# A change to a kernel

A Trainium2 kernel in Tile for eight cores. Each change is traced through the code before it is run; then its result is given, and at the end why.

## The inputs

From the reference program:

~~~python
D_MODEL = 1024
BATCH = 1
SEQ = 256
DEPTH = 2
MIX_WIDTH = D_MODEL
GMLP_WIDTH = MIX_WIDTH // 2
N_GMLP_HEADS = 8
GMLP_HEAD_DIM = GMLP_WIDTH // N_GMLP_HEADS
CHUNK = 128
DIFF_WIDTH = MIX_WIDTH - GMLP_WIDTH
N_DIFF_HEADS = 4
DIFF_V_DIM = DIFF_WIDTH // N_DIFF_HEADS
DIFF_HEAD_DIM = DIFF_V_DIM // 2
BLOCK_Q = 128
IN_WIDTH = 2 * GMLP_WIDTH + 3 * DIFF_WIDTH
D_FF = ((8 * D_MODEL // 3 + 127) // 128) * 128
N_EXPERTS = 8
TOP_K = 2
D_FF_EXPERT = D_FF
N_DENSE = (DEPTH + 1) // 2
N_MOE = DEPTH // 2
N_MOD = 6
EPS = 1e-6
kernel_name = "hybrid_gmlp_diffattn_moe_adaln"
_drawn_inputs = setup_float32
def setup_float32(seed: int = 0) -> dict:
    key = jax.random.key(0)
    ks = jax.random.split(key, 32)
    f32 = jnp.float32
    nrm = lambda k, shape, s: jax.random.normal(k, shape, f32) * s
    D = D_MODEL
    return {
        "x": nrm(ks[0], (BATCH, SEQ, D), 1.0),
        "c": nrm(ks[1], (BATCH, D), 1.0),
        "w_ada": nrm(ks[2], (DEPTH, D, N_MOD * D), 0.5 * D ** -0.5),
        "b_ada": nrm(ks[3], (DEPTH, N_MOD * D), 0.02),
        "norm1_g": 1.0 + nrm(ks[4], (DEPTH, D), 0.02),
        "norm2_g": 1.0 + nrm(ks[5], (DEPTH, D), 0.02),
        "w_in": nrm(ks[6], (DEPTH, D, IN_WIDTH), D ** -0.5),
        "w_out": nrm(ks[7], (DEPTH, MIX_WIDTH, D), MIX_WIDTH ** -0.5),
        "gmlp_vnorm_g": 1.0 + nrm(ks[8], (DEPTH, GMLP_WIDTH), 0.02),
        "gmlp_ws": nrm(ks[9], (DEPTH, N_GMLP_HEADS, CHUNK, CHUNK), CHUNK ** -0.5),
        "gmlp_bs": 1.0 + nrm(ks[10], (DEPTH, N_GMLP_HEADS, CHUNK), 0.1),
        "lam_q1": nrm(ks[11], (DEPTH, DIFF_HEAD_DIM), 0.1),
        "lam_k1": nrm(ks[12], (DEPTH, DIFF_HEAD_DIM), 0.1),
        "lam_q2": nrm(ks[13], (DEPTH, DIFF_HEAD_DIM), 0.1),
        "lam_k2": nrm(ks[14], (DEPTH, DIFF_HEAD_DIM), 0.1),
        "diff_subln_g": 1.0 + nrm(ks[15], (DEPTH, DIFF_V_DIM), 0.02),
        "ffn_w_gate": nrm(ks[16], (N_DENSE, D, D_FF), D ** -0.5),
        "ffn_w_up": nrm(ks[17], (N_DENSE, D, D_FF), D ** -0.5),
        "ffn_w_down": nrm(ks[18], (N_DENSE, D_FF, D), D_FF ** -0.5),
        "w_router": nrm(ks[19], (N_MOE, D, N_EXPERTS), D ** -0.5),
        "moe_w_gate": nrm(ks[20], (N_MOE, N_EXPERTS, D, D_FF_EXPERT), D ** -0.5),
        "moe_w_up": nrm(ks[21], (N_MOE, N_EXPERTS, D, D_FF_EXPERT), D ** -0.5),
        "moe_w_down": nrm(ks[22], (N_MOE, N_EXPERTS, D_FF_EXPERT, D), D_FF_EXPERT ** -0.5),
        "final_g": 1.0 + nrm(ks[23], (D,), 0.02),
    }
def setup_float32(seed=0):
    import zlib
    import numpy as np
    out = dict(_drawn_inputs(seed))
    spreads = {}
    factors = {'norm1_g': 7.039,
     'norm2_g': 3.762,
     'gmlp_vnorm_g': 8.0,
     'lam_q1': 4.446,
     'lam_k1': 4.929,
     'lam_q2': 6.103,
     'lam_k2': 5.383,
     'diff_subln_g': 25.076,
     'final_g': 8.525}
    for name, (base, spread) in spreads.items():
        noise = np.random.default_rng([zlib.crc32(name.encode()), seed]).standard_normal(out[name].shape)
        drawn = base * np.exp(spread * noise) if base else spread * noise
        out[name] = __import__('jax').numpy.asarray(drawn.astype(out[name].dtype))
    for name, factor in factors.items():
        out[name] = (out[name] * factor).astype(out[name].dtype)
    return out
def setup_inputs():
    return {k: jnp.asarray(v).astype(jnp.bfloat16) for k, v in setup_float32(0).items()}
~~~

## The kernel

This version passes the check below. Parts that the changes do not touch are left out, as marked.

~~~python
import math
from concourse import bass, mybir
F32 = mybir.dt.float32
F16 = mybir.dt.float16
BF = mybir.dt.bfloat16
I32 = mybir.dt.int32
ACT = mybir.ActivationFunctionType
ALU = mybir.AluOpType
AX = mybir.AxisListType
ALLC = ("core_a", "core_b", "hbm")
G = [list(range(8))]
EPS = 1e-6
XS = 1.0 / 16.0
HS = 1.0 / 16.0
GC = 2.0 * 0.7978845608028654 * 0.044715
CAP = 96
NF = 22
# ... lines 18 to 34 left out
def kernel(tc, ins, outs):
    nc = tc.nc
    V, S, PE, GP, SY = nc.vector, nc.scalar, nc.tensor, nc.gpsimd, nc.sync
    with tc.sbuf_pool(name="sb", bufs=1) as sb, tc.psum_pool(name="ps", bufs=8) as pp:
        S.preload_act_table_set("natural_log_exp_and_others")
        def T(shape, dt, name, tag=None, bufs=None):
            return sb.tile(shape, dt, name=name, tag=tag or name, bufs=bufs or 1)
        def PS(shape=(128, 512), dt=F32):
            return pp.tile(list(shape), dt, name="ps", tag="ps")
        def group(dsts, n):
            return tc.collective(replica_groups=G, shared_outs=[d for d in dsts], sems=n)
        def bcast(cc, i, dst, src, pattern="R p f -> S p R f"):
            return cc, cc.sems[i], cc.remote_dma_broadcast_einops(dst, src, remote_sem=cc.sems[i], repeat=pattern), dst
        def a2a(cc, i, dst, src, pattern="R p S f -> S p R f"):
            return cc, cc.sems[i], cc.remote_dma_broadcast_einops(dst, src, remote_sem=cc.sems[i], rearrange=pattern), dst
        def arrive(h):
            cc, sem, inc, dst = h
            cc.wait_inc(sem, inc, acquire=[dst])
# ... lines 53 to 59 stand in the diff
            issued.append(d)
            return d
        spid = SY.partition_id()
        c_sb = T([128, 8], BF, "c_sb")
        SY.dma_start(out=c_sb[:], in_=ins["c"][0, :].rearrange("(p j) -> p j", j=8))
        vecs = T([64, 128], BF, "vecs")
        S.dma_start(out=vecs[32:44, :], in_=ins["b_ada"][:, :].rearrange("l (k p) -> (l k) p", p=128))
        S.dma_start(out=vecs[0:16, :], in_=ins["norm1_g"][:, :].rearrange("l (k p) -> (l k) p", p=128))
        x_nat = T([128, 2, 1024], BF, "x_nat", "hid1")
        S.dma_start(out=x_nat[:], in_=ins["x"][0].rearrange("(t p) d -> p t d", p=128))
        S.dma_start(out=vecs[16:32, :], in_=ins["norm2_g"][:, :].rearrange("l (k p) -> (l k) p", p=128))
        S.dma_start(out=vecs[44:46, :], in_=ins["diff_subln_g"][:, :])
        S.dma_start(out=vecs[46:48, 0:64], in_=ins["gmlp_vnorm_g"][:, :])
        ws = T([128, 2, 128], BF, "ws")
        lamv = T([128, 4, 2, 64], BF, "lamv", "qT")
        bsB = T([64, 2, 128], BF, "bsB")
        wr = T([128, 8], BF, "wr")
# ... lines 77 to 88 stand in the diff
            bulk(win[l][:, :, 384:512], wv[:, :, bass.ds((spid // 2) * 128 + 1536, 128)])
            bulk(win[l][:, :, 256:384], wv[:, :, bass.ds((spid // 2) * 128 + 1024, 128)])
            bulk(win[l][:, :, 64:128], wv[:, :, bass.ds(spid * 64 + 512, 64)])
# ... lines 92 to 102 stand in the diff
        mg = T([128, 8, NF * 128], BF, "mg")
# ... lines 104 to 127 stand in the diff
        V.memset(eps_c[:], EPS)
        ident_f = T([128, 128], F32, "ident_f")
        GP.memset(ident_f[:], 0.0)
        GP.affine_select(out=ident_f[:], in_=ident_f[:], compare_op=ALU.not_equal, fill=1.0, base=0, pattern=[[-1, 128]], channel_multiplier=1)
        ident_b = T([128, 128], BF, "ident_b")
        V.tensor_copy(ident_b[:], ident_f[:])
        ident_h = T([128, 128], F16, "ident_h")
        V.tensor_copy(ident_h[:], ident_f[:])
        ones_b = T([128, 128], BF, "ones_b")
        V.memset(ones_b[:], 1.0)
        upper = T([128, 128], BF, "upper")
        GP.memset(upper[:], 1.0)
        GP.affine_select(out=upper[:], in_=upper[:], compare_op=ALU.is_ge, fill=0.0, base=0, pattern=[[1, 128]], channel_multiplier=-1)
        iota_i = T([128, 3 * CAP], I32, "iota_i", "sq")
# ... lines 142 to 148 stand in the diff
        maskb = T([128, 256], BF, "maskb")
        V.tensor_copy(maskb[:], band[:, bass.ds((1 - vpid % 2) * 128, 256)])
        ones8 = T([64, 128], F32, "ones8")
# ... lines 152 to 157 stand in the diff
        V.tensor_scalar(out=vT[:, 0:32], in0=ps[:, 0:32], scalar1=XS, scalar2=None, op0=ALU.mult)
        V.tensor_copy(vT[:, 32:46], ps[:, 32:46])
        V.tensor_copy(vT[0:64, 46:48], ps[0:64, 46:48])
        lam_init = [0.8 - 0.6 * math.exp(-0.3 * l) for l in range(2)]
        def sigmoid_neg(out, in_, scale=1.0, bias=None):
            if bias is None:
                S.activation(out, in_, ACT.Exp, scale=scale)
            else:
                S.activation(out, in_, ACT.Exp, scale=scale, bias=bias)
            S.activation(out, out, ACT.Ln, bias=1.0)
            S.activation(out, out, ACT.Exp, scale=-1.0)
        def rs_of(out, ssq, n, eps):
            p = out.shape[0]
            S.activation(out, ssq, ACT.Ln, scale=1.0 / n, bias=eps[0:p, :])
            S.activation(out, out, ACT.Exp, scale=-0.5)
        sc0 = T([128, 8], F32, "sc0")
        V.tensor_scalar(out=sc0[:], in0=c_sb[:], scalar1=-40.0, scalar2=None, op0=ALU.max)
# ... lines 175 to 191 stand in the diff
            g2 = T([128, 8], F32, f"gs2_{l}")
            V.scalar_tensor_tensor(out=g2[:], in0=mf[:, 32:40], scalar=1.0, in1=vT[:, 16 + 8 * l : 24 + 8 * l], op0=ALU.add, op1=ALU.mult)
            h1 = T([128, 8], F16, f"shh1_{l}")
            V.tensor_copy(h1[:], mf[:, 0:8])
            h2 = T([128, 8], F16, f"shh2_{l}")
            V.tensor_copy(h2[:], mf[:, 24:32])
            ow = T([128, 5], F32, f"own{l}")
            V.tensor_copy(ow[:, 0:1], mf[:, bass.ds(vpid + 16, 1)])
            V.tensor_copy(ow[:, 1:2], mf[:, bass.ds(vpid + 40, 1)])
            V.tensor_copy(ow[:, 2:3], g1[:, bass.ds(vpid, 1)])
            V.tensor_copy(ow[:, 3:4], g2[:, bass.ds(vpid, 1)])
            V.tensor_copy(ow[:, 4:5], mf[:, bass.ds(vpid + 24, 1)])
# ... lines 204 to 209 stand in the diff
        xT = T([128, 8, 256], BF, "xT", "recv")
        ssq0 = T([128, 2], F32, "ssq0")
        sqj = T([128, 1024], F32, "sqj", "part")
        for t in range(2):
# ... lines 214 to 220 stand in the diff
        rsP = T([128, 2], F32, "rsP")
        rsB = T([128, 256], F32, "rsB")
        rs_of(rsP[:], ssq0[:], NX, eps_x)
        ps = PS((128, 256))
        for t in range(2):
            diag = T([128, 128], F32, "diag", bufs=2)
# ... lines 227 to 236 stand in the diff
        GP.tensor_tensor(out=lp[:, 1], in0=lamv[:, 2], in1=lamv[:, 3], op=ALU.mult)
        ls = T([128, 2, 2], F32, "ls")
        V.tensor_reduce(out=ls[:], in_=lp[:], axis=AX.X, op=ALU.add)
        le = T([128, 2, 2], F32, "le")
        S.activation(le[:], ls[:], ACT.Exp)
        nlam = T([128, 2], F32, "nlam")
        V.tensor_tensor(out=nlam[:], in0=le[:, 1], in1=le[:, 0], op=ALU.subtract)
        for l in range(2):
            V.tensor_scalar(out=nlam[:, l : l + 1], in0=nlam[:, l : l + 1], scalar1=-lam_init[l], scalar2=None, op0=ALU.add)
            V.tensor_scalar(out=vT[:, 44 + l : 45 + l], in0=vT[:, 44 + l : 45 + l], scalar1=1.0 - lam_init[l], scalar2=None, op0=ALU.mult)
        wsT = T([128, 2, 128], BF, "wsT")
        for l in range(2):
            ps = PS((128, 128), BF)
# ... lines 250 to 338 stand in the diff
                va = T([64, 2, 128], F32, "va")
                V.scalar_tensor_tensor(
                    out=va[:], in0=vmp[0:64, :].rearrange("p (c t) -> p c t", c=2), scalar=vT[0:64, 46 + l : 47 + l],
# ... lines 342 to 350 stand in the diff
                for m in range(2):
                    for t in range(2):
                        PE.transpose(tp[:, m, t, :], pe[:, m, t * 128 : (t + 1) * 128], ident_h[:])
                    (S.copy if m == 0 else V.tensor_copy)(pT[:, m], tp[:, m])
                    for t in range(2):
                        PE.matmul(op[:, m, :], pT[:, m, t, :], vb[:, t, :], start=t == 0, stop=t == 1)
                V.reciprocal(Z[:], Z[:])
# ... lines 358 to 360 left out
                oo = T([128, 128], F32, "oo")
# ... lines 362 to 366 left out
                V.tensor_scalar(out=on[:], in0=oo[:], scalar1=oss[:], scalar2=None, op0=ALU.mult)
                tp = PS((128, 128), F16)
                PE.transpose(tp[:], on[:], ident_h[:])
                pb = T([128, 128], F16, "pb")
                V.tensor_scalar(out=pb[:], in0=tp[:], scalar1=vT[:, 44 + l : 45 + l], scalar2=None, op0=ALU.mult)
                hb = bcast(cc, 1, evb[:], pb[:])
                arrive(ha)
# ... lines 374 to 388 stand in the diff
            ps = PS((8, 256))
            PE.matmul(ps[:], ones_f[:, 0:8], sq[:], start=True, stop=True)
            V.tensor_copy(st[:, 0:256], ps[:])
            if router:
                xf = T([128, 256], F32, "xf", "u1")
                V.tensor_scalar(out=xf[:], in0=x_own[:], scalar1=own[1][:, 3:4], scalar2=None, op0=ALU.mult)
                ps = PS((8, 260))
                PE.matmul(ps[:, 0:256], wrf[:], xf[:], start=True, stop=True)
# ... lines 397 to 450 stand in the diff
            for i, w in enumerate((fg, fu)):
# ... lines 452 to 493 stand in the diff
        with group([stg[:], xn[:]], 2) as cc:
            n = stats(True)
            h0 = bcast(cc, 0, stg[:, 0:n], st[:, 0:n], "R e t -> S (R e) t")
            ps = PS((128, 256))
            for t in range(2):
                PE.matmul(ps[:, t * 128 : (t + 1) * 128], x_own[:, t * 128 : (t + 1) * 128], dg[:], start=True, stop=True)
            hn = T([128, 256], F16, "hi")
            S.copy(hn[:], ps[:])
            h1 = bcast(cc, 1, xn[:], hn[:])
# ... lines 503 to 508 left out
        ps = PS((128, 8))
        PE.matmul(ps[:], sth[:], sel8[:], start=True, stop=True)
        V.tensor_copy(lgb[:], ps[:])
        ps = PS((128, 2, 8))
# ... lines 513 to 516 left out
        lo = T([128, 2, 2], F32, "lo")
# ... lines 518 to 521 left out
        V.tensor_tensor(out=mask[:], in0=lg[:, :, bass.ds(vpid, 1)].rearrange("p t o -> p (t o)"), in1=m8[:, :, 1], op=ALU.is_ge)
# ... lines 523 to 531 left out
        V.tensor_tensor(out=posm[:], in0=pos[:, 0:2], in1=mask[:], op=ALU.mult)
        cnt = T([1, 1], I32, "cnt")
        V.tensor_copy(cnt[:], pos[0:1, 2:3])
        V.tensor_tensor(out=lo[:, :, 0], in0=lg[:, :, bass.ds(vpid, 1)].rearrange("p t o -> p (t o)"), in1=m8[:, :, 0], op=ALU.subtract)
        V.tensor_tensor(out=lo[:, :, 1], in0=m8[:, :, 1], in1=m8[:, :, 0], op=ALU.subtract)
        S.activation(lo[:], lo[:], ACT.Exp)
        gate = T([128, 2], F32, "gate")
        V.tensor_scalar(out=gate[:], in0=lo[:, :, 1], scalar1=1.0, scalar2=None, op0=ALU.add)
# ... lines 540 to 546 stand in the diff
            Pg = T([128, 2, CAP], F16, "Pg")
            for t in range(2):
                V.tensor_scalar(out=Pr[:, t, :], in0=slots, scalar1=posm[:, t : t + 1], scalar2=rsP[:, t : t + 1], op0=ALU.is_equal, op1=ALU.mult)
            hs = T([128, 8, CAP], F16, "hs")
            for k0 in range(0, 8, 4):
                ps = PS((128, 4, CAP))
# ... lines 553 to 558 left out
            PgT = T([CAP, 256], F16, "PgT")
# ... lines 560 to 562 left out
            V.tensor_copy(PgT[:], ps[0:CAP, :])
            hid = T([128, NF, CAP], F16, "hid", "hid1")
            for f in range(0, NF, 2):
                ps = PS((128, 2, 2, CAP))
                for j in range(2):
                    for i, w in enumerate((mg, mu)):
# ... lines 569 to 578 stand in the diff
                    PE.matmul(od[h][0:CAP, :], hid[:, ft, :], mdf(ft)[:, h * 512 : (h + 1) * 512], start=ft == 0, stop=ft == NF - 1)
# ... lines 580 to 627 stand in the diff
~~~

## The check

Each version is built for the chip and then run in the instruction-level simulator with its race detector on. The run must end, and the outputs must be finite and agree with the reference within bounds. A version can fail by a data race, a semaphore race, a deadlock, NaN or inf, wrong values, a read of memory that it has not written, or a refusal by the build. The simulator fills memory that was never written with NaN and refuses most reads of bytes that still belong to an earlier tile. Tile gives a tile its slot at its first write; tiles of one tag take their slots in the order in which the code first writes them, while other ready work may be reordered; a deadlock over slots is found when the kernel is built.

## Change 1, to the kernel above

~~~diff
--- before.py
+++ after.py
@@ -53,7 +53,7 @@
         def dep(a, b):
             tc.add_manual_dep(a.ins, b.ins.name, mybir.DependencyInfo(mybir.DependencyClass.Sync, mybir.DependencyReason.DATA), reason="order")
         issued = []
-        def bulk(out, in_, back=2):
+        def bulk(out, in_, back=3):
             d = SY.dma_start(out=out, in_=in_)
             if len(issued) >= back:
                 dep(d, issued[-back])
@@ -77,12 +77,13 @@
         fgB = T([128, 128], BF, "fgB")
         wada = [None, None]
         win = [None, None]
-        woa, wob = [None, None], [None, None]
+        wo = [None, None]
         def load_ada(l):
             wada[l] = T([128, 8, 768], BF, f"wada{l}", "wada")
             src = ins["w_ada"][l].rearrange("(p j) f -> p j f", j=8)
             for h in range(2):
-                bulk(wada[l][:, 4 * h : 4 * h + 4], src[:, 4 * h : 4 * h + 4])
+                sl = slice(384 * h, 384 * h + 384)
+                bulk(wada[l][:, :, sl], src[:, :, sl])
         def load_in(l):
             win[l] = T([128, 8, 512], BF, f"win{l}", "win")
             wv = ins["w_in"][l].rearrange("(k p) f -> p k f", p=128)
@@ -92,11 +93,9 @@
             bulk(win[l][:, :, 128:256], wv[:, :, bass.ds((spid // 2) * 128 + 2048, 128)])
             bulk(win[l][:, :, 0:64], wv[:, :, bass.ds(spid * 64, 64)])
         def load_out(l):
-            woa[l] = T([128, 8, 128], BF, f"woa{l}", "woa")
-            wob[l] = T([128, 4, 128], BF, f"wob{l}", "wob")
-            GP.memset(woa[l][64:128, :, :], 0.0)
-            bulk(woa[l][0:64], ins["w_out"][l, 0:512].rearrange("(h p) f -> p h f", p=64))
-            bulk(wob[l][:], ins["w_out"][l, 512:1024].rearrange("(h p) f -> p h f", p=128))
+            wo[l] = (T([64, 8, 128], BF, f"woa{l}", "woa"), T([128, 4, 128], BF, f"wob{l}", "wob"))
+            bulk(wo[l][0][:], ins["w_out"][l, 0:512].rearrange("(h p) f -> p h f", p=64))
+            bulk(wo[l][1][:], ins["w_out"][l, 512:1024].rearrange("(h p) f -> p h f", p=128))
         fgu = T([128, 2, 8, 352], BF, "fgu")
         fg, fu = fgu[:, 0], fgu[:, 1]
         fd = T([128, 3, 1024], BF, "fd")
@@ -104,24 +103,18 @@
         mu = T([128, 8, NF * 128], BF, "mu")
         def load_gu(f):
             sl = slice(f * 256, f * 256 + 256)
-            bulk(mg[:, :, sl], ins["moe_w_gate"][0, 0].rearrange("(k p) f -> p k f", p=128)[:, :, sl])
-            bulk(mu[:, :, sl], ins["moe_w_up"][0, 0].rearrange("(k p) f -> p k f", p=128)[:, :, sl])
+            for dst, n in ((mg, "moe_w_gate"), (mu, "moe_w_up")):
+                for k in (0, 4):
+                    bulk(dst[:, k : k + 4, sl], ins[n][0, 0].rearrange("(k p) f -> p k f", p=128)[:, k : k + 4, sl])
         load_ada(0)
-        GP.dma_start(out=ws[:], in_=ins["gmlp_ws"][:, 0].rearrange("l t s -> t l s"))
-        for i, n in enumerate(("lam_q1", "lam_k1", "lam_q2", "lam_k2")):
-            GP.dma_start(out=lamv[:, i], in_=ins[n][:, :].unsqueeze(0).broadcast_to([128, 2, 64]))
-        GP.dma_start(out=bsB[:], in_=ins["gmlp_bs"][:, 0, :].unsqueeze(0).broadcast_to([64, 2, 128]))
-        GP.dma_start(out=wr[:], in_=ins["w_router"][0])
-        GP.dma_start(out=fgB[:], in_=ins["final_g"][:].unsqueeze(0).broadcast_to([128, 128]))
         load_in(0)
         load_out(0)
         for d, n in ((fg, "ffn_w_gate"), (fu, "ffn_w_up")):
-            bulk(d, ins[n][0].rearrange("(k p) f -> p k f", p=128))
+            for k in (0, 4):
+                bulk(d[:, k : k + 4], ins[n][0].rearrange("(k p) f -> p k f", p=128)[:, k : k + 4])
         bulk(fd[:, 0:2], ins["ffn_w_down"][0, 0:256].rearrange("(k p) f -> p k f", p=128))
         bulk(fd[0:96, 2], ins["ffn_w_down"][0, 256:352])
-        GU_AT = 0
-        for f in range(3):
-            load_gu(f)
+        load_ada(1)
         ones_f = T([128, 128], F32, "ones_f")
         V.memset(ones_f[:], 1.0)
         eps_c = T([128, 1], F32, "eps_c")
@@ -142,7 +135,7 @@
         GP.iota(iota_i[:], pattern=[[1, 3 * CAP]], base=1, channel_multiplier=0)
         iota = T([128, 3 * CAP], F32, "iota")
         V.tensor_copy(iota[:], iota_i[:])
-        band = T([128, 384], BF, "band", "part")
+        band = T([128, 384], BF, "band", "eva")
         GP.memset(band[:], 0.0)
         GP.affine_select(out=band[:], in_=band[:], compare_op=ALU.is_ge, fill=-1e30, base=128, pattern=[[-1, 384]], channel_multiplier=1)
         vpid = V.partition_id()
@@ -152,6 +145,12 @@
         V.memset(ones8[:], 0.125)
         sel8 = T([64, 8], F32, "sel8")
         V.tensor_reduce(out=sel8[:], in_=ident_f[0:64, 0:64].rearrange("p (r e) -> p e r", e=8), axis=AX.X, op=ALU.add)
+        GP.dma_start(out=ws[:], in_=ins["gmlp_ws"][:, 0].rearrange("l t s -> t l s"))
+        for i, n in enumerate(("lam_q1", "lam_k1", "lam_q2", "lam_k2")):
+            GP.dma_start(out=lamv[:, i], in_=ins[n][:, :].unsqueeze(0).broadcast_to([128, 2, 64]))
+        GP.dma_start(out=bsB[:], in_=ins["gmlp_bs"][:, 0, :].unsqueeze(0).broadcast_to([64, 2, 128]))
+        GP.dma_start(out=wr[:], in_=ins["w_router"][0])
+        GP.dma_start(out=fgB[:], in_=ins["final_g"][:].unsqueeze(0).broadcast_to([128, 128]))
         ps = PS((128, 64), BF)
         PE.transpose(ps[:, 0:48], vecs[0:48, :], ident_b[0:48, 0:48])
         vT = T([128, 64], F32, "vT")
@@ -175,17 +174,23 @@
         sigmoid_neg(sc0[:], sc0[:], -1.0)
         scT = T([128, 8], F16, "scT")
         V.tensor_tensor(out=scT[:], in0=sc0[:], in1=c_sb[:], op=ALU.mult)
-        gs1, gs2, shh1, shh2, own, shf2 = [], [], [], [], [], []
-        def modulation(l):
+        gs1, gs2, shh1, shh2, own, shf2, mods_sb, m_sb = [], [], [], [], [], [], [], []
+        def order(a, b):
+            tc.add_manual_dep(a.ins, b.ins.name, mybir.DependencyInfo(mybir.DependencyClass.NoSync, mybir.DependencyReason.DATA), reason="order")
+        def modulation(l, last=None):
             ps = PS((128, 8))
             for i in range(6):
                 for j in range(8):
-                    PE.matmul(ps[:, i : i + 1], wada[l][:, j, i * 128 : (i + 1) * 128], scT[:, j : j + 1], start=j == 0, stop=j == 7)
+                    mm = PE.matmul(ps[:, i : i + 1], wada[l][:, j, i * 128 : (i + 1) * 128], scT[:, j : j + 1], start=j == 0, stop=j == 7)
+                    if last is not None:
+                        order(mm, last)
             m = T([128, 6], F32, f"m{l}")
             V.tensor_tensor(out=m[:], in0=ps[:, 0:6], in1=vT[:, 32 + 6 * l : 38 + 6 * l], op=ALU.add)
             mods = T([128, 8, 6], F32, f"mods{l}")
-            with group([mods[:]], 1) as cc:
-                arrive(bcast(cc, 0, mods[:], m[:]))
+            mods_sb.append(mods)
+            m_sb.append(m)
+        def modulation_use(l):
+            mods = mods_sb[l]
             mf = mods[:].rearrange("p r i -> p (r i)")
             g1 = T([128, 8], F32, f"gs1_{l}")
             V.scalar_tensor_tensor(out=g1[:], in0=mf[:, 8:16], scalar=1.0, in1=vT[:, 8 * l : 8 * l + 8], op0=ALU.add, op1=ALU.mult)
@@ -204,6 +209,8 @@
             gs1.append(g1), gs2.append(g2), shh1.append(h1), shh2.append(h2), own.append(ow)
             shf2.append(mf[:, 24:32])
         modulation(0)
+        with group([mods_sb[0][:]], 1) as cc:
+            arrive(bcast(cc, 0, mods_sb[0][:], m_sb[0][:]))
         eps_x = T([128, 1], F32, "eps_x")
         V.memset(eps_x[:], EPS * XS * XS)
         NX = 1024.0 / (XS * XS)
@@ -214,7 +221,8 @@
             ps = PS((128, 8, 128), BF)
             for k in range(8):
                 PE.transpose(ps[:, k, :], x_nat[:, t, k * 128 : (k + 1) * 128], ident_b[:])
-            V.tensor_copy(xT[:, :, t * 128 : (t + 1) * 128], ps[:])
+            (V.tensor_copy if t == 0 else S.copy)(xT[:, :, t * 128 : (t + 1) * 128], ps[:])
+        for t in range(2):
             S.activation(sqj[:], x_nat[:, t, :], ACT.Square, accum_out=ssq0[:, t : t + 1])
         x_own = T([128, 256], F32, "x_own")
         V.tensor_copy(x_own[:], xT[:, bass.ds(vpid, 1), :].rearrange("p o t -> p (o t)"))
@@ -227,10 +235,15 @@
             V.tensor_scalar(out=diag[:], in0=ident_f[:], scalar1=rsP[:, t : t + 1], scalar2=None, op0=ALU.mult)
             PE.matmul(ps[:, t * 128 : (t + 1) * 128], ones_f[:], diag[:], start=True, stop=True)
         V.tensor_copy(rsB[:], ps[:])
+        modulation_use(0)
         xh = T([128, 8, 256], F16, "xh")
         xl = T([128, 8, 256], F16, "xl")
         for k in range(8):
-            S.activation(xh[:, k, :], xT[:, k, :], ACT.Copy, scale=gs1[0][:, k : k + 1])
+            if k % 2:
+                S.activation(xh[:, k, :], xT[:, k, :], ACT.Copy, scale=gs1[0][:, k : k + 1])
+            else:
+                V.tensor_scalar(out=xh[:, k, :], in0=xT[:, k, :], scalar1=gs1[0][:, k : k + 1], scalar2=None, op0=ALU.mult)
+        for k in range(8):
             V.scalar_tensor_tensor(out=xl[:, k, :], in0=xT[:, k, :], scalar=gs1[0][:, k : k + 1], in1=xh[:, k, :], op0=ALU.mult, op1=ALU.subtract)
         lp = T([128, 2, 2, 64], F32, "lp", "kT")
         GP.tensor_tensor(out=lp[:, 0], in0=lamv[:, 0], in1=lamv[:, 1], op=ALU.mult)
@@ -250,89 +263,90 @@
             PE.transpose(ps[:], ws[:, l, :], ident_b[:])
             V.tensor_copy(wsT[:, l, :], ps[:])
             GP.affine_select(out=wsT[:, l, :], in_=wsT[:, l, :], compare_op=ALU.is_ge, fill=0.0, base=0, pattern=[[1, 128]], channel_multiplier=-1)
-        eva = T([128, 8, 256], F16, "eva")
-        GP.memset(eva[64:128], 0.0)
+        eva = T([64, 8, 256], F16, "eva")
         evb = T([128, 8, 128], F16, "evb")
         qm = T([128, 2, 128], F32, "qm")
         GP.memset(qm[:], 0.0)
-        def gelu(out, x, tmp):
+        def gelu(out, x, tmp, clamp):
             S.activation(tmp, x, ACT.Square)
             V.scalar_tensor_tensor(out=tmp, in0=tmp, scalar=1.0 / 0.044715, in1=x, op0=ALU.add, op1=ALU.mult)
-            V.tensor_scalar(out=tmp, in0=tmp, scalar1=-40.0 / GC, scalar2=None, op0=ALU.max)
+            if clamp:
+                V.tensor_scalar(out=tmp, in0=tmp, scalar1=-40.0 / GC, scalar2=None, op0=ALU.max)
             sigmoid_neg(tmp, tmp, -GC)
             V.tensor_tensor(out=out, in0=x, in1=tmp, op=ALU.mult)
-        def mixer(l):
+        bq, bnat = [None, None], [None, None]
+        def mixer_bias(l):
             W = win[l]
             bps = PS((128, 8))
             for n, (a, b) in enumerate(((256, 384), (0, 64))):
                 for k in range(8):
                     PE.matmul(bps[0 : b - a, n : n + 1], W[:, k, a:b], shh1[l][:, k : k + 1], start=k == 0, stop=k == 7)
-            bq = T([128, 2], F32, f"bq{l}")
-            V.tensor_copy(bq[:, 0:1], bps[:, 0:1])
-            V.tensor_copy(bq[0:64, 1:2], bps[0:64, 1:2])
+            bq[l] = T([128, 2], F32, f"bq{l}")
+            V.tensor_scalar(out=bq[l][:, 0:1], in0=bps[:, 0:1], scalar1=0.125, scalar2=None, op0=ALU.mult)
+            V.tensor_copy(bq[l][0:64, 1:2], bps[0:64, 1:2])
             shB = T([128, 8, 128], F16, "shB", "t1", 2)
             V.tensor_copy(shB[:], shh1[l][:].unsqueeze(2).broadcast_to([128, 8, 128]))
             bn = PS((128, 192))
             for k in range(8):
                 PE.matmul(bn[:], shB[:, k, :], W[:, k, 64:256], start=k == 0, stop=k == 7)
-            bnat = T([128, 192], F32, "bnat")
-            V.tensor_copy(bnat[:], bn[:])
+            bnat[l] = T([128, 192], F32, f"bnat{l}", "bnat")
+            V.tensor_copy(bnat[l][:], bn[:])
+        def mixer(l, hook):
+            W = win[l]
             kp = PS((128, 256))
             qp = PS((128, 256))
-            vb = T([128, 2, 128], F16, "vb")
-            gv = T([128, 2, 64], F32, "gv")
             up = PS((128, 256))
-            def qk(i, src):
+            sp = PS((128, 2, 256))
+            for i, src in enumerate((xh, xl)):
                 for k in range(8):
                     PE.matmul(kp[:], W[:, k, 384:512], src[:, k, :], start=i == 0 and k == 0, stop=i == 1 and k == 7)
                 for k in range(8):
                     PE.matmul(qp[:], W[:, k, 256:384], src[:, k, :], start=i == 0 and k == 0, stop=i == 1 and k == 7)
-            qk(0, xh)
-            nat = []
-            for t in range(2):
-                ps = PS((128, 192))
-                nat.append(ps)
-                for k in range(8):
-                    PE.matmul(ps[:], xh[:, k, t * 128 : (t + 1) * 128], W[:, k, 64:256], start=k == 0, stop=k == 7)
-            for k in range(8):
-                PE.matmul(up[0:64, :], W[:, k, 0:64], xh[:, k, :], start=k == 0, stop=k == 7)
-            qk(1, xl)
-            for t in range(2):
-                V.scalar_tensor_tensor(out=gv[:, t, :], in0=nat[t][:, 0:64], scalar=rsP[:, t : t + 1], in1=bnat[:, 0:64], op0=ALU.mult, op1=ALU.add)
-            gg = T([128, 2, 64], F32, "gg")
-            gt = T([128, 2, 64], F32, "gt")
-            gelu(gg[:], gv[:], gt[:])
-            gss = T([128, 2], F32, "gss")
-            for t in range(2):
-                S.activation(gt[:, t, :], gg[:, t, :], ACT.Square, accum_out=gss[:, t : t + 1])
-            rs_of(gss[:], gss[:], 64.0, eps_c)
-            vn = T([128, 2, 64], F16, "vn")
-            for t in range(2):
-                V.tensor_scalar(out=vn[:, t, :], in0=gg[:, t, :], scalar1=gss[:, t : t + 1], scalar2=None, op0=ALU.mult)
+            for m in range(2):
+                PE.matmul(sp[:, m, :], ident_b[:], maskb[:], start=True, stop=False)
             kT = T([128, 256], F32, "kT")
             V.tensor_tensor(out=kT[:], in0=kp[:], in1=rsB[:], op=ALU.mult)
-            qT = T([128, 256], F32, "qT")
-            V.tensor_tensor(out=qT[:], in0=qp[:], in1=rsB[:], op=ALU.mult)
-            for m in range(2):
-                sl = slice(64 * m, 64 * m + 64)
-                V.tensor_scalar(out=qm[sl, m, :], in0=qT[sl, bass.ds((vpid % 2) * 128, 128)], scalar1=bq[sl, 0:1], scalar2=0.125, op0=ALU.add, op1=ALU.mult)
-            sp = PS((128, 2, 256))
-            for m in range(2):
-                PE.matmul(sp[:, m, :], ident_b[:], maskb[:], start=True, stop=False)
-                PE.matmul(sp[:, m, :], qm[:, m, :], kT[:], start=False, stop=True)
+            qT = T([128, 128], F32, "qT")
+            qd = bass.ds((vpid % 2) * 128, 128)
+            V.tensor_tensor(out=qT[:], in0=qp[:, qd], in1=rsB[:, qd], op=ALU.mult)
+            if l == 0:
+                mixer_bias(0)
+            S.activation(qm[0:64, 0, :], qT[0:64, :], ACT.Identity, bias=bq[l][0:64, 0:1], scale=0.125)
+            V.tensor_scalar(out=qm[64:128, 1, :], in0=qT[64:128, :], scalar1=0.125, scalar2=bq[l][64:128, 0:1], op0=ALU.mult, op1=ALU.add)
             mx = T([128, 2], F32, "mx")
             pe = T([128, 2, 256], F16, "pe")
             Z = T([128, 2], F32, "Z")
             for m in range(2):
+                PE.matmul(sp[:, m, :], qm[:, m, :], kT[:], start=False, stop=True)
                 V.tensor_reduce(out=mx[:, m : m + 1], in_=sp[:, m, :], axis=AX.X, op=ALU.max, negate=True)
                 S.activation(pe[:, m, :], sp[:, m, :], ACT.Exp, bias=mx[:, m : m + 1], accum_out=Z[:, m : m + 1])
-            with group([eva[0:64], evb[:]], 2) as cc:
+            vb = T([128, 2, 128], F16, "vb")
+            gv = T([128, 2, 64], F32, "gv")
+            for t in range(2):
+                ps = PS((128, 192))
+                for k in range(8):
+                    PE.matmul(ps[:], xh[:, k, t * 128 : (t + 1) * 128], W[:, k, 64:256], start=k == 0, stop=k == 7)
+                V.scalar_tensor_tensor(out=gv[:, t, :], in0=ps[:, 0:64], scalar=rsP[:, t : t + 1], in1=bnat[l][:, 0:64], op0=ALU.mult, op1=ALU.add)
+                V.scalar_tensor_tensor(out=vb[:, t, :], in0=ps[:, 64:192], scalar=rsP[:, t : t + 1], in1=bnat[l][:, 64:192], op0=ALU.mult, op1=ALU.add)
+            for k in range(8):
+                PE.matmul(up[0:64, :], W[:, k, 0:64], xh[:, k, :], start=k == 0, stop=k == 7)
+            gg = T([128, 2, 64], F32, "gg")
+            gt = T([128, 2, 64], F32, "gt")
+            gelu(gg[:], gv[:], gt[:], True)
+            gss = T([128, 2], F32, "gss")
+            for t in range(2):
+                S.activation(gt[:, t, :], gg[:, t, :], ACT.Square, accum_out=gss[:, t : t + 1])
+            rs_of(gss[:], gss[:], 64.0, eps_c)
+            vn = T([128, 2, 64], F16, "vn")
+            for t in range(2):
+                V.tensor_scalar(out=vn[:, t, :], in0=gg[:, t, :], scalar1=gss[:, t : t + 1], scalar2=None, op0=ALU.mult)
+            with group([eva[:], evb[:]], 2) as cc:
                 u1 = T([64, 256], F32, "u1")
                 V.tensor_tensor(out=u1[:], in0=up[0:64, :], in1=rsB[0:64, :], op=ALU.mult)
-                V.tensor_scalar(out=u1[:], in0=u1[:], scalar1=bq[0:64, 1:2], scalar2=None, op0=ALU.add)
+                V.tensor_scalar(out=u1[:], in0=u1[:], scalar1=bq[l][0:64, 1:2], scalar2=-7.0, op0=ALU.add, op1=ALU.max)
                 u2 = T([64, 256], F32, "u2")
                 ut = T([64, 256], F32, "ut")
-                gelu(u2[:], u1[:], ut[:])
+                gelu(u2[:], u1[:], ut[:], False)
                 vmp = PS((128, 256))
                 for t in range(2):
                     PE.matmul(vmp[0:64, t * 128 : (t + 1) * 128], vn[:, t, :], wsT[:, l, :], start=True, stop=True)
@@ -342,9 +356,7 @@
                     in1=bsB[:, l, :].unsqueeze(1).broadcast_to([64, 2, 128]), op0=ALU.mult, op1=ALU.add)
                 pa = T([64, 256], F16, "pa")
                 V.tensor_tensor(out=pa[:], in0=va[:].rearrange("p c t -> p (c t)"), in1=u2[:], op=ALU.mult)
-                ha = bcast(cc, 0, eva[0:64], pa[:])
-                for t in range(2):
-                    V.scalar_tensor_tensor(out=vb[:, t, :], in0=nat[t][:, 64:192], scalar=rsP[:, t : t + 1], in1=bnat[:, 64:192], op0=ALU.mult, op1=ALU.add)
+                ha = bcast(cc, 0, eva[:], pa[:])
                 tp = PS((128, 2, 2, 128), F16)
                 pT = T([128, 2, 2, 128], F16, "pT")
                 op = PS((128, 2, 128))
@@ -374,15 +386,16 @@
                 arrive(hb)
             yp = PS((128, 256))
             for h in range(8):
-                PE.matmul(yp[:], woa[l][:, h, :], eva[:, h, :], start=h == 0, stop=False)
+                last = PE.matmul(yp[:], wo[l][0][:, h, :], eva[:, h, :], start=h == 0, stop=False)
+            hook(last)
             for h in range(4):
-                PE.matmul(yp[:], wob[l][:, h, :], evb[:, 2 * h : 2 * h + 2, :], start=False, stop=h == 3)
+                PE.matmul(yp[:], wo[l][1][:, h, :], evb[:, 2 * h : 2 * h + 2, :], start=False, stop=h == 3)
             V.scalar_tensor_tensor(out=x_own[:], in0=yp[:], scalar=own[l][:, 0:1], in1=x_own[:], op0=ALU.mult, op1=ALU.add)
         st = T([8, 520], F32, "st")
         stg = T([64, 520], F32, "stg")
         GP.memset(st[:], 0.0)
         wrf = T([128, 8], F32, "wrf")
-        V.tensor_copy(wrf[:], wr[:])
+        GP.tensor_copy(wrf[:], wr[:])
         def stats(router=False):
             sq = T([128, 256], F32, "sq")
             S.activation(sq[:], x_own[:], ACT.Square)
@@ -397,54 +410,57 @@
                 S.copy(st[:, 256:512], ps[:, 0:256])
                 ps = PS((8, 260))
                 PE.matmul(ps[:, 0:1], wrf[:], own[1][:, 4:5], start=True, stop=True)
-                V.tensor_copy(st[:, 512:513], ps[:, 0:1])
+                S.copy(st[:, 512:513], ps[:, 0:1])
             return 520 if router else 256
         def rs_col():
             ps = PS((128, 2))
             for t in range(2):
                 PE.matmul(ps[:, t : t + 1], stg[:, t * 128 : (t + 1) * 128], ones8[:, 0:1], start=True, stop=True)
             rs_of(rsP[:], ps[:], NX, eps_x)
-        def send_norm(scol, lo):
-            with group([xh[:], stg[:]] + ([xl[:]] if lo else []), 3 if lo else 2) as cc:
+        def send_norm(scol, lo, extra=None):
+            with group([xh[:], stg[:]] + ([xl[:]] if lo else []) + ([extra[0]] if extra else []), 3 if lo or extra else 2) as cc:
                 hi = T([128, 256], F16, "hi")
                 V.tensor_scalar(out=hi[:], in0=x_own[:], scalar1=scol, scalar2=None, op0=ALU.mult)
-                h0 = bcast(cc, 0, xh[:], hi[:])
+                hs = [bcast(cc, 0, xh[:], hi[:])]
                 n = stats()
-                h1 = bcast(cc, 1, stg[:, 0:n], st[:, 0:n], "R e t -> S (R e) t")
                 if lo:
                     lw = T([128, 256], F16, "lw")
                     V.scalar_tensor_tensor(out=lw[:], in0=x_own[:], scalar=scol, in1=hi[:], op0=ALU.mult, op1=ALU.subtract)
-                    h2 = bcast(cc, 2, xl[:], lw[:])
-                arrive(h0)
-                arrive(h1)
-                if lo:
-                    arrive(h2)
-            if lo:
-                rs_col()
+                    hs.append(bcast(cc, 2, xl[:], lw[:]))
+                hs.append(bcast(cc, 1, stg[:, 0:n], st[:, 0:n], "R e t -> S (R e) t"))
+                if extra:
+                    hs.append(bcast(cc, 2, extra[0], extra[1]))
+                for h in hs:
+                    arrive(h)
             ps = PS((128, 256))
             PE.matmul(ps[:], ones8[:], stg[:, 0:256], start=True, stop=True)
             rs_of(rsB[:], ps[:], NX, eps_x)
-        mixer(0)
+            if lo:
+                rs_col()
+        FT = [(0, 128), (128, 128), (256, 96)]
+        bg = T([128, 3, 2], F32, "bg")
+        GP.memset(bg[:], 0.0)
+        def ffn_bias(last):
+            bp = PS((128, 8))
+            for ft, (o, n) in enumerate(FT):
+                for i, w in enumerate((fg, fu)):
+                    for k in range(8):
+                        mm = PE.matmul(bp[0:n, 2 * ft + i : 2 * ft + i + 1], w[:, k, o : o + n], shh2[0][:, k : k + 1], start=k == 0, stop=k == 7)
+                        order(mm, last)
+            for ft, (o, n) in enumerate(FT):
+                V.tensor_copy(bg[0:n, ft, :], bp[0:n, 2 * ft : 2 * ft + 2])
+            V.tensor_scalar(out=bg[:, :, 1], in0=bg[:, :, 1], scalar1=HS, scalar2=None, op0=ALU.mult)
+            modulation(1, last)
+        mixer(0, ffn_bias)
         load_in(1)
+        load_gu(0)
+        load_gu(1)
         load_out(1)
-        load_ada(1)
-        for f in range(3, NF // 2):
+        for f in range(2, NF // 2):
             load_gu(f)
-        send_norm(own[0][:, 3:4], False)
-        FT = [(0, 128), (128, 128), (256, 96)]
-        bp = PS((128, 8))
-        for ft, (o, n) in enumerate(FT):
-            for i, w in enumerate((fg, fu)):
-                for k in range(8):
-                    PE.matmul(bp[0:n, 2 * ft + i : 2 * ft + i + 1], w[:, k, o : o + n], shh2[0][:, k : k + 1], start=k == 0, stop=k == 7)
-        bg = T([128, 3, 2], F32, "bg")
-        V.memset(bg[:], 0.0)
-        for ft, (o, n) in enumerate(FT):
-            V.tensor_copy(bg[0:n, ft, :], bp[0:n, 2 * ft : 2 * ft + 2])
-        V.tensor_scalar(out=bg[:, :, 1], in0=bg[:, :, 1], scalar1=HS, scalar2=None, op0=ALU.mult)
-        rs2 = T([128, 2, 256], F32, "rs2", "osel")
-        V.tensor_copy(rs2[:, 0, :], rsB[:])
-        V.tensor_scalar(out=rs2[:, 1, :], in0=rsB[:], scalar1=HS, scalar2=None, op0=ALU.mult)
+        send_norm(own[0][:, 3:4], False, (mods_sb[1][:], m_sb[1][:]))
+        rs2 = T([128, 256], F32, "rs2", "osel")
+        V.tensor_scalar(out=rs2[:], in0=rsB[:], scalar1=HS, scalar2=None, op0=ALU.mult)
         hid0 = T([128, 3, 256], F16, "hid0", "hs")
         for ft, (o, n) in enumerate(FT):
             ps = PS((128, 2, 256))
@@ -452,42 +468,50 @@
                 for k in range(8):
                     PE.matmul(ps[0:n, i, :], w[:, k, o : o + n], xh[:, k, :], start=k == 0, stop=k == 7)
             t1 = T([128, 2, 256], F32, "t1", bufs=2)
-            V.tensor_tensor(out=t1[0:n], in0=ps[0:n], in1=rs2[0:n], op=ALU.mult)
+            V.tensor_tensor(out=t1[0:n, 0], in0=ps[0:n, 0], in1=rsB[0:n], op=ALU.mult)
+            V.tensor_scalar(out=t1[0:n, 0], in0=t1[0:n, 0], scalar1=bg[0:n, ft, 0:1], scalar2=-40.0, op0=ALU.add, op1=ALU.max)
             sg = T([128, 256], F32, "sg", bufs=2)
-            V.tensor_scalar(out=sg[0:n], in0=t1[0:n, 0, :], scalar1=bg[0:n, ft, 0:1], scalar2=-40.0, op0=ALU.add, op1=ALU.max)
-            sigmoid_neg(sg[0:n], sg[0:n], -1.0)
-            V.scalar_tensor_tensor(out=sg[0:n], in0=t1[0:n, 1, :], scalar=bg[0:n, ft, 1:2], in1=sg[0:n], op0=ALU.add, op1=ALU.mult)
-            V.scalar_tensor_tensor(out=hid0[0:n, ft, :], in0=t1[0:n, 0, :], scalar=bg[0:n, ft, 0:1], in1=sg[0:n], op0=ALU.add, op1=ALU.mult)
-        modulation(1)
-        part = T([128, 8, 256], F16, "part")
-        recv = T([128, 8, 256], F16, "recv")
+            sigmoid_neg(sg[0:n], t1[0:n, 0], -1.0)
+            V.tensor_tensor(out=t1[0:n, 1], in0=ps[0:n, 1], in1=rs2[0:n], op=ALU.mult)
+            V.scalar_tensor_tensor(out=t1[0:n, 1], in0=t1[0:n, 1], scalar=bg[0:n, ft, 1:2], in1=t1[0:n, 0], op0=ALU.add, op1=ALU.mult)
+            V.tensor_tensor(out=hid0[0:n, ft, :], in0=t1[0:n, 1], in1=sg[0:n], op=ALU.mult)
+        part = T([128, 2, 8, 128], F16, "part")
+        recv = T([128, 2, 8, 128], F16, "recv")
         g2s = T([128, 1], F32, "g2s")
         V.tensor_scalar(out=g2s[:], in0=own[0][:, 1:2], scalar1=1.0 / HS, scalar2=None, op0=ALU.mult)
-        for b in range(0, 8, 2):
-            ps = PS((128, 2, 256))
-            for i in range(2):
-                for ft, (o, n) in enumerate(FT):
-                    PE.matmul(ps[:, i, :], fd[0:n, ft, (b + i) * 128 : (b + i + 1) * 128], hid0[0:n, ft, :], start=ft == 0, stop=ft == 2)
-            (V.tensor_copy if b % 4 == 0 else S.copy)(part[:, b : b + 2, :], ps[:])
-        with group([recv[:]], 1) as cc:
-            arrive(a2a(cc, 0, recv[:], part[:]))
+        with group([recv[:]], 2) as cc:
+            hs = []
+            for t in range(2):
+                for b in range(0, 8, 4):
+                    ps = PS((128, 4, 128))
+                    for i in range(4):
+                        for ft, (o, n) in enumerate(FT):
+                            down = PE.matmul(
+                                ps[:, i, :], fd[0:n, ft, (b + i) * 128 : (b + i + 1) * 128], hid0[0:n, ft, t * 128 : (t + 1) * 128],
+                                start=ft == 0, stop=ft == 2)
+                    (V.tensor_copy if b == 0 else S.copy)(part[:, t, b : b + 4, :], ps[:])
+                hs.append(a2a(cc, t, recv[:, t], part[:, t]))
+            for h in hs:
+                arrive(h)
+        modulation_use(1)
+        mixer_bias(1)
         ps = PS((128, 256))
-        for r in range(8):
-            PE.matmul(ps[:], ident_h[:], recv[:, r, :], start=r == 0, stop=r == 7)
+        for t in range(2):
+            for r in range(8):
+                PE.matmul(ps[:, t * 128 : (t + 1) * 128], ident_h[:], recv[:, t, r, :], start=r == 0, stop=r == 7)
         V.scalar_tensor_tensor(out=x_own[:], in0=ps[:], scalar=g2s[:], in1=x_own[:], op0=ALU.mult, op1=ALU.add)
         md_spec = [(0, 4, "md0"), (4, 5, "fgu"), (9, 3, "fd"), (12, 6, "wada"), (18, 4, "win")]
         mds = [T([128, n, 1024], BF, f"md{a}", tg) for a, n, tg in md_spec]
         for (a, n, _), t in zip(md_spec, mds):
-            for o in range(0, n, 2):
-                w = min(2, n - o)
+            for o in range(n):
                 f = a + o
-                bulk(t[:, o : o + w], ins["moe_w_down"][0, 0, f * 128 : (f + w) * 128].rearrange("(k p) f -> p k f", p=128))
+                bulk(t[:, o], ins["moe_w_down"][0, 0, f * 128 : (f + 1) * 128])
         def mdf(ft):
             for (a, n, _), t in zip(md_spec, mds):
                 if a <= ft < a + n:
                     return t[:, ft - a]
         send_norm(own[1][:, 2:3], True)
-        mixer(1)
+        mixer(1, lambda last: None)
         xn = T([128, 8, 256], F16, "xn", "xl")
         dg = T([128, 128], F32, "dg", "o0")
         V.tensor_scalar(out=dg[:], in0=ident_f[:], scalar1=own[1][:, 3:4], scalar2=None, op0=ALU.mult)
@@ -540,7 +564,6 @@
         V.reciprocal(gate[:], gate[:])
         V.tensor_tensor(out=gate[:], in0=gate[:], in1=lo[:, :, 0], op=ALU.mult)
         shsel = shf2[1]
-        GP.memset(part[:], 0.0)
         def expert(p):
             slots = iota[:, p * CAP : (p + 1) * CAP]
             Pr = T([128, 2, CAP], F16, "Pr")
@@ -569,10 +592,11 @@
                         for k in range(8):
                             PE.matmul(ps[:, i, j, :], w[:, k, (f + j) * 128 : (f + j + 1) * 128], hs[:, k, :], start=k == 0, stop=k == 7)
                 sg = T([128, 2, CAP], F32, "sgm", "sg", 2)
-                V.tensor_scalar(out=sg[:], in0=ps[:, 0], scalar1=-40.0, scalar2=None, op0=ALU.max)
-                sigmoid_neg(sg[:], sg[:], -1.0)
-                V.scalar_tensor_tensor(out=sg[:], in0=ps[:, 1], scalar=HS, in1=sg[:], op0=ALU.mult, op1=ALU.mult)
-                V.tensor_tensor(out=hid[:, f : f + 2, :], in0=ps[:, 0], in1=sg[:], op=ALU.mult)
+                gl = T([128, 2, CAP], F32, "gl", "t1", 2)
+                V.tensor_scalar(out=gl[:], in0=ps[:, 0], scalar1=-40.0, scalar2=None, op0=ALU.max)
+                sigmoid_neg(sg[:], gl[:], -1.0)
+                V.scalar_tensor_tensor(out=gl[:], in0=ps[:, 1], scalar=HS, in1=gl[:], op0=ALU.mult, op1=ALU.mult)
+                V.tensor_tensor(out=hid[:, f : f + 2, :], in0=gl[:], in1=sg[:], op=ALU.mult)
             od = [PS((128, 512)) for _ in range(2)]
             for ft in range(NF):
                 for h in range(2):
@@ -580,48 +604,55 @@
             osel = T([CAP, 1024], F16, "osel")
             V.tensor_copy(osel[:, 0:512], od[0][0:CAP, :])
             S.copy(osel[:, 512:1024], od[1][0:CAP, :])
-            for b in range(0, 8, 2):
-                ps = PS((128, 2, 256))
-                for i in range(2):
-                    PE.matmul(ps[:, i, :], osel[:, (b + i) * 128 : (b + i + 1) * 128], PgT[:], start=True, stop=True)
-                if p:
-                    V.tensor_tensor(out=part[:, b : b + 2, :], in0=ps[:], in1=part[:, b : b + 2, :], op=ALU.add)
-                else:
-                    (V.tensor_copy if b % 4 == 0 else S.copy)(part[:, b : b + 2, :], ps[:])
+            for t in range(2):
+                for b in range(0, 8, 4):
+                    ps = PS((128, 4, 128))
+                    for i in range(4):
+                        PE.matmul(ps[:, i, :], osel[:, (b + i) * 128 : (b + i + 1) * 128], PgT[:, t * 128 : (t + 1) * 128], start=True, stop=True)
+                    dst = part[:, t, b : b + 4, :]
+                    if p:
+                        V.tensor_tensor(out=dst, in0=ps[:], in1=dst, op=ALU.add)
+                    else:
+                        (V.tensor_copy if b == 0 else S.copy)(dst, ps[:])
+        dg2 = T([128, 128], F16, "dg2")
+        V.tensor_scalar(out=dg2[:], in0=ident_f[:], scalar1=own[1][:, 1:2], scalar2=1.0 / HS, op0=ALU.mult, op1=ALU.mult)
+        fgS = T([128, 128], F32, "fgS", "oo")
+        V.tensor_scalar(out=fgS[:], in0=fgB[:], scalar1=XS, scalar2=None, op0=ALU.mult)
         expert(0)
         count = nc.values_load(cnt[0:1, 0:1], min_val=0, max_val=256)
         with tc.If(count > CAP):
             for p in (1, 2):
                 expert(p)
-        dg2 = T([128, 128], F16, "dg2")
-        V.tensor_scalar(out=dg2[:], in0=ident_f[:], scalar1=own[1][:, 1:2], scalar2=1.0 / HS, op0=ALU.mult, op1=ALU.mult)
-        fgS = T([128, 128], F32, "fgS", "oo")
-        V.tensor_scalar(out=fgS[:], in0=fgB[:], scalar1=XS, scalar2=None, op0=ALU.mult)
-        with group([recv[:]], 1) as cc:
-            arrive(a2a(cc, 0, recv[:], part[:]))
-        fx = PS((128, 2, 128))
-        for t in range(2):
-            PE.matmul(fx[:, t, :], x_own[:, t * 128 : (t + 1) * 128], ident_f[:], start=True, stop=False)
-            for r in range(8):
-                PE.matmul(fx[:, t, :], recv[:, r, t * 128 : (t + 1) * 128], dg2[:], start=False, stop=r == 7)
-        yn = T([128, 130], F32, "yn")
+        with group([recv[:]], 2) as cc:
+            hs = [a2a(cc, t, recv[:, t], part[:, t]) for t in range(2)]
+            for h in hs:
+                arrive(h)
+        yn = T([128, 2, 65], F32, "yn")
+        yg = T([128, 2, 8, 65], F32, "yg")
         ynh = yn[:].bitcast(F16)
-        for t in range(2):
-            fj = T([128, 128], F32, "diag", bufs=2)
-            S.activation(fj[:], fx[:, t, :], ACT.Square, accum_out=yn[:, 128 + t : 129 + t])
-        V.tensor_tensor(out=ynh[:, 0:256].rearrange("p (t d) -> p t d", t=2), in0=fx[:], in1=fgS[:].unsqueeze(1).broadcast_to([128, 2, 128]), op=ALU.mult)
-        yg = T([128, 8, 130], F32, "yg", "eva")
-        with group([yg[:]], 1) as cc:
-            arrive(bcast(cc, 0, yg[:], yn[:]))
-        fs = T([128, 2], F32, "fs")
-        V.tensor_reduce(out=fs[:], in_=yg[:, :, 128:130].rearrange("p r t -> p t r"), axis=AX.X, op=ALU.add)
-        rs_of(fs[:], fs[:], NX, eps_x)
         ygh = yg[:].bitcast(F16)
         o_sb = T([128, 2, 8, 128], BF, "o_sb", "xh")
+        with group([yg[:]], 2) as cc:
+            hs = []
+            for t in range(2):
+                fx = PS((128, 128))
+                PE.matmul(fx[:], x_own[:, t * 128 : (t + 1) * 128], ident_f[:], start=True, stop=False)
+                for r in range(8):
+                    PE.matmul(fx[:], recv[:, t, r, :], dg2[:], start=False, stop=r == 7)
+                fj = T([128, 128], F32, "diag", bufs=2)
+                S.activation(fj[:], fx[:], ACT.Square, accum_out=yn[:, t, 64:65])
+                V.tensor_tensor(out=ynh[:, t, 0:128], in0=fx[:], in1=fgS[:], op=ALU.mult)
+                hs.append(bcast(cc, t, yg[:, t], yn[:, t]))
+            for h in hs:
+                arrive(h)
+        fs = T([128, 2], F32, "fs")
         for t in range(2):
-            src = ygh[:, :, t * 128 : (t + 1) * 128]
+            V.tensor_reduce(out=fs[:, t : t + 1], in_=yg[:, t, :, 64], axis=AX.X, op=ALU.add)
+            rs_of(fs[:, t : t + 1], fs[:, t : t + 1], NX, eps_x)
+            src = ygh[:, t, :, 0:128]
             if t == 0:
                 V.tensor_scalar(out=o_sb[:, t], in0=src, scalar1=fs[:, t : t + 1], scalar2=None, op0=ALU.mult)
             else:
-                S.activation(o_sb[:, t], src, ACT.Copy, scale=fs[:, t : t + 1])
+                V.tensor_scalar(out=o_sb[:, t, 0:5], in0=src[:, 0:5], scalar1=fs[:, t : t + 1], scalar2=None, op0=ALU.mult)
+                S.activation(o_sb[:, t, 5:8], src[:, 5:8], ACT.Copy, scale=fs[:, t : t + 1])
             SY.dma_start(out=outs[0][0, t * 128 : (t + 1) * 128, :], in_=o_sb[:, t].rearrange("p r d -> p (r d)"))
~~~

### Trace

1. Hunks in order.
   - `bulk` gets `back=3`.
   - `wo` pairs replace `woa`/`wob`, and the first tile shrinks to 64 partitions.
   - Weight loads are cut differently. `load_ada(1)` moves up front, and the `load_gu` calls move behind the mixer.
   - The GP loads move down.
   - `band` goes to tag `eva`.
   - `modulation` splits into a matmul part, a send and `modulation_use`.
   - The `xT` copy and `xh` are shared between V and S.
   - `eva` has 64 partitions and no memset.
   - `gelu` gets a clamp flag, and `mixer_bias` is split out.
   - The mixer's matmuls are reordered, with `sp` mask matmuls issued early.
   - A hook carries `ffn_bias` and `modulation(1)`.
   - `send_norm` carries an extra payload.
   - `rs2`, `t1` and `sg` are reshuffled, and `part`/`recv` become [128,2,8,128] with two sends.
   - The `part` memset is removed, and `gl` takes tag `t1`.
   - `yn`/`yg` are split by t, and the final output copy is split too.

2. `load_ada(1)` before `modulation(0)`: does tag `wada`, one slot, lock up? The first write of `wada1` needs the release of `wada0`, which needs the 48 matmuls of `modulation(0)`. Those need both halves of `wada0` and `scT`. The halves precede it on SY; `c_sb` was loaded on SY earlier, and `vecs` comes over S. Nothing that `modulation(0)` needs sits behind `load_ada(1)` on SY, so no cycle forms. The `back=3` dependencies all point to earlier transfers.

3. The 384-column cut of `wada` covers 0:384 and 384:768 over all eight j, so every byte is written. The k cuts (0:4, 4:8) cover `fgu`, `mg` and `mu`. The `load_gu` calls run 0, 1, 2..10, giving 11 × 256 = 2816 columns = NF × 128. The down weights go one block at a time, 22 in all.

4. Tag `eva`: `band` (768 bytes) is read by the `maskb` copy, then `eva` (8 × 256 × 2 = 4096 bytes) is first written by the broadcast. The projection now contracts over 64 partitions of `wo[l][0]` and `eva`, both fully written, so the dropped memsets hide no unwritten rows. `yg` gets its own 2 × 8 × 65 × 4 = 4160 bytes. The total cannot be formed from the printed lines.

5. `modulation_use(0)` runs after `arrive` of the `mods0` broadcast. `mods1` is sent in `send_norm` on `cc.sems[2]` with `lo` False, so sems 0, 1 and 2 have one user each. With `lo` True sem 2 belongs to `xl` and `extra` is None. `modulation_use(1)` and `mixer_bias(1)` come after that group, and `win[1]` is loaded after `mixer(0)`. The `bnat` tag holds `bnat0` until `mixer(0)` is done, and `bnat1` follows.

6. Operands in `mixer`. `qm[64:128, 1]` gets 0.125·qT + 0.125·bq, equal to the old (qT + bq)·0.125. The blocks `qm[64:128, 0]` and `qm[0:64, 1]` stay zero from the memset. `u1` is floored at -7: the exponent is 0.07135 × (343 + 156.5) ≈ 35.6, so exp stays finite in fp32.

7. The PSUM use of `sp`. The tile is `PS((128, 2, 256))` F32: 2 × 256 × 4 = 2048 bytes, exactly one bank, with m=0 in columns 0..255 and m=1 in 256..511. The new code writes:
   `for m in range(2): PE.matmul(sp[:, m, :], ident_b[:], maskb[:], start=True, stop=False)`
   and only later, in another loop, `PE.matmul(sp[:, m, :], qm[:, m, :], kT[:], start=False, stop=True)`.
   Are two groups now open in one bank? Yes, both over all 128 partitions, so in all four quadrants.

8. Written bits by hand.
   - Mask m=0, start: all bits of the bank cleared, then 0..255 set; data is the mask.
   - Mask m=1, start: the whole 2 KiB bank is cleared again, including 0..255, then only 256..511 set. The m=0 mask data remains, but its bits are clear.
   - Score m=0, start=False: bits 0..255 are clear, so the product overwrites the mask.
   - Score m=1, start=False: bits 256..511 are set, so the product is added to the mask.
   The Trainium skill's PSUM page states this case: a second `first_mm` in the same bank and quadrant clears the first group's bits, and the next matmul of the first group overwrites its partial sum without an error.

9. Can another order save it? Score m=0 needs `qm`, which comes from `qp`, `rsB` and `bq`. Mask m=1 needs only `ident_b` and `maskb` and precedes score m=0 in the code, writing the same tile's bank. The MATMULs finish in program order, and no printed line puts score 0 ahead of mask 1. The old code had mask and score of m=0 both issued before the mask of m=1, so no bits were lost there.

10. Effect. `maskb` holds -1e30 for later keys. Without it, map 0 has a softmax over all 256 keys. On an even core the query rows are 0..127, so 128 future keys plus the upper triangle of the diagonal block enter; on an odd core the upper triangle enters. `mx`, `pe` and `Z` for m=0 remain finite. The result goes through `op[:, 0]` into the head output and `evb` on every core, in both layers.

11. Other PSUM groups: `bps`, `bp`, the `down` loops and the `x_own` sum finish each group before the next start in their bank. `kp` and `qp` have separate banks. `yp` stays open across the hook, but `bp` and the modulation tile are other slots. Slot order kp, qp, sp, bps, bn, nat, nat, up has 8 tiles in `mixer(0)`; `vmp` and later ones wait for a freed slot, and the readers of `kp`/`qp` need none of the later tiles.

12. `part`/`recv`: `part[:, t]` is filled by two copies of four blocks for each t, then sent on sem t; together they cover all 2 × 8 × 128. `expert(0)` writes all of `part` before the conditional experts read it, so the removed memset fed nothing. `recv[:, t, r, :]` matches the `S p R f` layout.

13. Final part: `ynh[:, t, 0:128]` occupies words 0..63 of the 65, and the sum of squares is word 64. `yg[:, t, :, 64]` and `ygh[:, t, :, 0:128]` match. `o_sb` is covered by 0:5 and 5:8.

14. Weighing. The slot and semaphore changes show no cycle and no shared count. The lost mask for m=0 follows on every schedule that the code allows, raises no error on a chip by the PSUM page and stays finite. The forecast is that the run ends and the outputs disagree with the reference, because half of the differential attention is no longer causal.

Verdict before the run: it gives wrong values (chance of passing: 4 in 100).

### Result

The version was refused by the build.

~~~text
ValueError: Not enough space for pool "sb" with 209.5625 kb per partition, max_allocated=0 in MemoryType.SB. There was 207.8740234375 kb per partition left
Pool allocated at kernel.py:45
~~~

## Trying a fix

The message says pool "sb" asks for 209.5625 kb per partition where 207.874 kb is left, about 1.69 kb too much. The change set this off with `yg = T([128, 2, 8, 65], F32, "yg")`. Its 2 × 8 × 65 × 4 = 4160 bytes formerly shared tag `eva` and now form a slot of their own, while `eva` still needs 4096. Sharing again makes one 4160-byte slot and saves 4096 bytes. A repair must free 1.69 kb; this place suits because `eva` is last read in `mixer(1)`, before `yg` is written. Behind the refusal lies the fault of steps 7 to 10: the second mask matmul clears the written bits of the first. Both masks may stay early if only m=0 has the start flag.

~~~diff
--- before.py
+++ after.py
@@ -304,5 +304,5 @@
                     PE.matmul(qp[:], W[:, k, 256:384], src[:, k, :], start=i == 0 and k == 0, stop=i == 1 and k == 7)
             for m in range(2):
-                PE.matmul(sp[:, m, :], ident_b[:], maskb[:], start=True, stop=False)
+                PE.matmul(sp[:, m, :], ident_b[:], maskb[:], start=m == 0, stop=False)
             kT = T([128, 256], F32, "kT")
             V.tensor_tensor(out=kT[:], in0=kp[:], in1=rsB[:], op=ALU.mult)
@@ -629,5 +629,5 @@
                 arrive(h)
         yn = T([128, 2, 65], F32, "yn")
-        yg = T([128, 2, 8, 65], F32, "yg")
+        yg = T([128, 2, 8, 65], F32, "yg", "eva")
         ynh = yn[:].bitcast(F16)
         ygh = yg[:].bitcast(F16)
~~~

The pool falls by 4 kb to about 205.56 kb, below 207.87. `yg` waits only for readers of `eva` that finished in `mixer(1)`, so no slot cycle forms. Mask m=0 clears the bank; mask m=1 finds clear bits, overwrites and sets them; both scores then add. This relies on the two ready mask matmuls staying in code order. The remaining risk is a race or deadlock in the many reordered parts, which the refusal hid. Chance of passing: 80 in 100.

The patched version stopped with an error in the simulator.

~~~text
concourse.bass_interp.WorkerFailure: Worker process crashed during simulation: 1 (exit code 1), 2 (exit code 1), 3 (exit code 1), 4 (exit code 1), 5 (exit code 1), 6 (exit code 1), 7 (exit code 1), 8 (exit code 1)
Worker 1 raised RuntimeError: I-446: start=False matmul into ps_366 outside an open accumulation group in that PSUM bank (none started, already stopped, or the data belongs to another group): missing start=True?
(The other workers' errors are in this exception's `raised`, and on stderr.)
~~~

### A second try, on top of the first

The space fault is gone: the version was built and reached the simulator. The patch fell short in its edit of the start flag. Worker 1 refuses I-446, a `start=False` matmul into `ps_366` outside an open group in its bank. That is likely score m=1 in `sp`: score m=0 with `stop=True` came before it, and the message names "already stopped". Clear bits let mask m=1 overwrite, but score m=1 then likely finds no group open in the bank. A repair can give mask m=1 `start=True` and issue it after score m=0 has closed the first group. Mask m=0 can stay early, which keeps that part of the reordering.

~~~diff
--- before.py
+++ after.py
@@ -303,6 +303,5 @@
                 for k in range(8):
                     PE.matmul(qp[:], W[:, k, 256:384], src[:, k, :], start=i == 0 and k == 0, stop=i == 1 and k == 7)
-            for m in range(2):
-                PE.matmul(sp[:, m, :], ident_b[:], maskb[:], start=m == 0, stop=False)
+            PE.matmul(sp[:, 0, :], ident_b[:], maskb[:], start=True, stop=False)
             kT = T([128, 256], F32, "kT")
             V.tensor_tensor(out=kT[:], in0=kp[:], in1=rsB[:], op=ALU.mult)
@@ -318,4 +317,6 @@
             Z = T([128, 2], F32, "Z")
             for m in range(2):
+                if m == 1:
+                    PE.matmul(sp[:, 1, :], ident_b[:], maskb[:], start=True, stop=False)
                 PE.matmul(sp[:, m, :], qm[:, m, :], kT[:], start=False, stop=True)
                 V.tensor_reduce(out=mx[:, m : m + 1], in_=sp[:, m, :], axis=AX.X, op=ALU.max, negate=True)
~~~

Each map now has its own start and stop, and group 0 is closed before group 1 opens. The reads of map 0 by V and S come first in code and share the bank, so mask m=1 waits for them, and through them for score m=0. Clearing bits leaves map 0's data intact. The order of PSUM slots stays the same. The remaining risk is a fault elsewhere in the reordered parts, or that `ps_366` is another tile. Chance of passing: 80 in 100.

The patched version passed the check.

The run confirms that the pool fits and that every accumulation is accepted; the patched version was not run on a chip. The patch cures both faults and gives up the early issue of mask m=1, which now waits for map 0's reads. A tile of its own for each map, in separate banks, might keep both masks early. "Both masks may stay early if only m=0 has the start flag": the simulator refused that form. The refusal is a rule of the check, likely on score m=1 after score m=0's `stop=True`: by the PSUM page, `last_mm` has no effect on trn2, and a later group in disjoint columns may go without its own start, because its first matmul finds its bits clear and overwrites. That `ps_366` is `sp` was a reading, which the pass supports.

## Why change 1 failed

By the pool's rule, tiles of one tag share its slots, each sized to the largest tile, and in `T` a tile without a tag argument takes its name as its tag, through `tag=tag or name`; no other tile uses the tag `yg`, so `yg` gets a slot of its own. Before the change the fourth argument "eva" of `yg` put it into the slot of `eva`, where it added only 64 bytes; the change dropped that argument.

The second fault was in PSUM. By the Trainium skill's PSUM page, a start clears the written bits of the whole bank in each quadrant written, so a later matmul of an earlier, still open group overwrites its partial sum. The old loop finished mask and score of one map before the next start. In the first try the simulator also refused a `start=False` matmul outside an open accumulation group in its PSUM bank.

On a chip. The build refuses this version, so no program exists and nothing reaches a chip.

The trace in hindsight. Step 4 stopped too early. It noted that "`yg` gets its own 2 × 8 × 65 × 4 = 4160 bytes" and ended with "The total cannot be formed from the printed lines", without trying the sum. The printed tiles alone suffice. With slots padded to 32 bytes and double buffers counted, they come to about 213,500 bytes, 208.5 KiB, already above the limit; the tiles left out can only add to it. The largest are `mg` and `mu` at 45056 bytes each, `wada` 12288, `fgu` 11264, and `win` and `md0` at 8192 each.

Steps 7 to 10 hold as a reading of the written bits, but no run tested the two early starts: the refusal came first, and the tries changed the flags before anything was simulated. The patched version closes map 0's group before map 1's start. Step 14 ranked this fault first although a build refusal precedes any value. Its forecast that the run ends with wrong outputs, and the verdict drawn from it, were false, because the version was never built.

To carry over. When a change gives a tile a slot of its own in a nearly full pool, for instance by dropping its tag argument, add up the printed slots in bytes, padding included, before judging values. Check too that no `start=True` falls into a PSUM bank and quadrant where another group is still open. Where the simulator checks accumulation groups as it did here, check also that each `start=False` matmul finds a group open in its PSUM bank and quadrant, not one already stopped.
